# A change to a kernel

A Trainium2 kernel in Tile. Each change is traced through the code before it is run; then its result is given, and at the end why.

## The inputs

From the reference program:

~~~python
D_MODEL = 1024
BATCH = 1
SEQ = 1024
DEPTH = 2
N_MEM = 256
N_EVEN = (DEPTH + 1) // 2
N_ODD = DEPTH // 2
MIX_WIDTH = D_MODEL
EPS = 1e-6
MLA_HEADS = 8
MLA_NOPE = 64
MLA_ROPE = 32
MLA_V = 64
MLA_Q_RANK = 256
MLA_KV_RANK = 128
ROPE_THETA = 10000.0
Q_BLOCK = 128
GLA_HEADS = 4
GLA_DK = 64
GLA_DV = 128
GLA_GATE_RANK = 16
GLA_TAU = 16.0
GLA_CHUNK = 64
MLSTM_HEADS = 4
MLSTM_DH = MIX_WIDTH // MLSTM_HEADS
MLSTM_CONV = 4
MLSTM_CHUNK = 64
XATTN_HEADS = 4
XATTN_DH = D_MODEL // XATTN_HEADS
D_FF = 4 * D_MODEL
EVEN_SPLITS = (MLA_Q_RANK, MLA_KV_RANK, MLA_ROPE, GLA_HEADS * GLA_DK, GLA_HEADS * GLA_DK,
               GLA_HEADS * GLA_DV, GLA_GATE_RANK, GLA_HEADS * GLA_DV)
EVEN_IN = sum(EVEN_SPLITS)
EVEN_OUT = MLA_HEADS * MLA_V + GLA_HEADS * GLA_DV
kernel_name = "hybrid_mla_gla_mlstm_sandwich_trunk"
~~~

The reference program's inputs, by name, type and shape:

~~~text
x: float32 [1, 1024, 1024]
mem: float32 [1, 256, 1024]
positions: int32 [1, 1024]
g_mix_pre: float32 [2, 1024]
g_mix_post: float32 [2, 1024]
g_xattn_pre: float32 [2, 1024]
g_xattn_post: float32 [2, 1024]
g_mem: float32 [2, 1024]
g_ffn_pre: float32 [2, 1024]
g_ffn_post: float32 [2, 1024]
ev_w_in: float32 [1, 1024, 1968]
ev_g_q: float32 [1, 256]
ev_w_uq: float32 [1, 256, 768]
ev_g_kv: float32 [1, 128]
ev_w_ukv: float32 [1, 128, 1024]
ev_w_gate: float32 [1, 16, 256]
ev_b_gate: float32 [1, 256]
ev_g_gla: float32 [1, 128]
ev_w_out: float32 [1, 1024, 1024]
od_w_in: float32 [1, 1024, 2048]
od_conv_w: float32 [1, 4, 1024]
od_conv_b: float32 [1, 1024]
od_w_q: float32 [1, 4, 256, 256]
od_w_k: float32 [1, 4, 256, 256]
od_w_v: float32 [1, 4, 256, 256]
od_w_gates: float32 [1, 3072, 8]
od_b_gates: float32 [1, 8]
od_g_hnorm: float32 [1, 1024]
od_skip: float32 [1, 1024]
od_w_out: float32 [1, 1024, 1024]
xa_w_q: float32 [2, 1024, 1024]
xa_w_k: float32 [2, 1024, 1024]
xa_w_v: float32 [2, 1024, 1024]
xa_w_o: float32 [2, 1024, 1024]
ffn_w1: float32 [2, 1024, 4096]
ffn_w2: float32 [2, 4096, 1024]
~~~

## The kernel

This version passes the check below. Parts that the changes do not touch are left out, as marked.

~~~python
import math
from contextlib import ExitStack, contextmanager
import concourse.bass as bass
import concourse.tile as tile
from concourse import mybir
F32 = mybir.dt.float32
F32R = mybir.dt.float32r
I32 = mybir.dt.int32
U8 = mybir.dt.uint8
AF = mybir.ActivationFunctionType
ALU = mybir.AluOpType
AX = mybir.AxisListType
P = 128
D = 1024
S = 1024
NT = S // P
HALF = 512
EPS = 1e-6
NEG = -1.0e30
LEVELS = (64, 32, 16, 8, 4, 2, 1)
STAGES = ("mem", "mix0", "xa0", "ffn0", "mix1", "xa1", "ffn1")
UNITS = 45
RAW = 3
SIDE = (1, 3, 5, 7, 9, 11, 13)
def half_cols(half):
    return slice(half * HALF, half * HALF + HALF)
def tok_cols(i):
    return slice((i % 4) * P, (i % 4) * P + P)
class Stream:
    def __init__(self, k, srcs, ahead, lo_eng="dve"):
        self.k, self.srcs, self.ahead, self.lo_eng = k, list(srcs), ahead, lo_eng
        self.got, self.n = [], 0
    def fill(self, upto):
        while len(self.got) < min(upto, len(self.srcs)):
            self.got.append(self.k.fetch(self.srcs[len(self.got)], self.lo_eng))
    def next(self):
        self.fill(self.n + 1 + self.ahead)
        r = self.got[self.n]
        self.got[self.n] = None
        self.n += 1
        return r
class Trunk:
    def __init__(self, tc, T, out, stages=STAGES):
        self.tc, self.nc, self.T, self.out = tc, tc.nc, T, out
        self.stages = stages
    def u(self, shape, dt=F32, name="u"):
        return self.up.tile(shape, dt, tag="u", name=name)
    def sm(self, shape, dt=F32, name="s", bufs=2):
        return self.sp.tile(shape, dt, tag=name, name=name, bufs=bufs)
    def t2(self):
        return self.sm([P, 512], name="t2", bufs=3)
    def p1(self, name="p1"):
        return self.pp1.tile([P, 512], F32, tag="p1", name=name)
    def p2(self, name="p2"):
        return self.pp2.tile([P, 2, 512], F32, tag="p2", name=name)
    def parts(self, shape, name):
        return self.u(shape, F32R, name + "h"), self.u(shape, F32R, name + "l")
    @contextmanager
    def psum(self, n1, n2):
        PS = bass.MemoryType.PSUM
        with ExitStack() as es:
            if n1:
                self.pp1 = es.enter_context(self.tc.tile_pool(name=f"ps1_{self.npool}", bufs=n1, space=PS, reuse_waits="tile"))
            if n2:
                self.pp2 = es.enter_context(self.tc.tile_pool(name=f"ps2_{self.npool}", bufs=n2, space=PS, reuse_waits="tile"))
            self.npool += 1
            yield
    def const(self, name):
        src = self.T[name]
        t = self.cp.tile(list(src.shape), F32, name="c_" + name)
        self.nc.sync.dma_start(t, src)
        return t
    def dram(self, name, shape):
        return self.dp.tile(shape, F32, tag=name, name=name)
    def split(self, hi, lo, src, hi_eng="act", lo_eng="dve"):
        nc = self.nc
        if hi_eng == "act":
            nc.scalar.activation(hi, src, AF.Copy)
        elif hi_eng == "dve":
            nc.vector.tensor_copy(hi, src)
        else:
            nc.gpsimd.tensor_copy(hi, src)
        e = nc.vector if lo_eng == "dve" else nc.gpsimd
        e.tensor_tensor(lo, src, hi.bitcast(F32), ALU.subtract)
    def acc3(self, out, terms):
        n = len(terms)
        for i, ((lh, ll), (rh, rl)) in enumerate(terms):
            self.nc.tensor.matmul(out, lh, rh, start=i == 0, stop=False)
            self.nc.tensor.matmul(out, lh, rl, start=False, stop=False)
            self.nc.tensor.matmul(out, ll, rh, start=False, stop=i == n - 1)
    def fetch(self, src, lo_eng="dve"):
        raw = self.rp.tile([P, 1024], F32, tag="raw", name="raw")
        self.nc.sync.dma_start(raw, src)
        hi, lo = self.parts([P, 1024], "w")
        self.split(hi, lo, raw, "act", lo_eng)
        return hi, lo
    def stream_of(self, sub):
        T, l = self.T, int(sub[-1])
        if sub[:2] == "xa":
            return Stream(self, [T["xa_w_q"][l, j] for j in range(8)], 1)
        if sub[:3] == "ffn":
            return Stream(self, [T["ffn_w1" if k == "u" else "ffn_w2"][l, j] for k, j in self.ffn_order()], 3)
        if l == 0:
            return Stream(self, [T["w_in0"][j] for j in (4, 5, 6, 7, 0)] + [T["w_gvr"][j] for j in range(8)] + [T["w_in0"][j] for j in (1, 2, 3)], 3)
        return Stream(self, [T["w_in1"][j] for j in range(16)], 2)
    def prefetch(self, n):
        if self.after is not None:
            self.W = self.stream_of(self.after)
            self.W.fill(n)
    def take(self, sub):
        W = self.W or self.stream_of(sub)
        self.W = None
        return W
    def rstd(self, dst, src):
        self.nc.gpsimd.tensor_scalar(dst, src, EPS, None, ALU.add)
        self.nc.gpsimd.tensor_tensor(dst, dst, self.mhalf[:dst.shape[0], :dst.shape[-1]], ALU.pow)
    def bcast_row(self, row):
        return row.broadcast_to([P, row.shape[-1]])
    def load_gain(self, row):
        g = self.u([P, D], F32, "gain")
        self.nc.sync.dma_start(g, self.bcast_row(row))
        return g
    def hn_tiles(self, half):
        if self.hn[half] is None:
            self.hn[half] = [self.parts([P, 2, HALF], "hn") for _ in range(4)]
    def hn_rhs(self, k, half):
        h, l = self.hn[half][k // 2]
        return h[:, k % 2, :], l[:, k % 2, :]
    def hn_lhs(self, k, i):
        h, l = self.hn[i // 4][k // 2]
        return h[:, k % 2, tok_cols(i)], l[:, k % 2, tok_cols(i)]
    def transpose_hn(self, hn, i):
        nc = self.nc
        self.hn_tiles(i // 4)
        for g in range(2):
            ps = self.p1("tp")
            for q in range(4):
                k = 4 * g + q
                nc.tensor.transpose(ps[:, q * P:(q + 1) * P], hn[:, k * P:(k + 1) * P], self.ident)
            v = ps.rearrange("p (a c) -> p a c", c=P)
            for q in range(2):
                h, l = self.hn[i // 4][2 * g + q]
                self.split(h[:, :, tok_cols(i)], l[:, :, tok_cols(i)], v[:, 2 * q:2 * q + 2, :])
    def norm_pre(self, h, gpre, hn=None):
        nc = self.nc
        st = self.sm([P, 2], name="st", bufs=6)
        hn = self.u([P, D], F32, "hn") if hn is None else hn
        nc.scalar.activation(hn, h, AF.Square, scale=1.0 / 32, accum_out=st[:, 0:1])
        self.rstd(st[:, 1:2], st[:, 0:1])
        nc.vector.scalar_tensor_tensor(hn, h, st[:, 1:2], gpre, ALU.mult, ALU.mult)
        return hn
    def open_tail(self):
        self.hn = [None, None]
        return [None if g is None else self.load_gain(g) for g in self.g_rows]
    def tail(self, i, y, gpost, gpre):
        nc = self.nc
        st = self.sm([P, 2], name="st", bufs=6)
# ... lines 158 to 169 left out
    def flush(self, keep=0):
        while len(self.late) > keep:
            self.late.pop(0)()
    def side(self, n=1):
        for _ in range(n):
            if self.memory is not None and next(self.memory, None) is None:
                self.memory = None
    def out_proj(self, ops, ws):
        ps = self.p2("op")
# ... lines 179 to 190 left out
    def feature_major(self, w, half, name):
        ps = self.p1(name)
        self.acc3(ps, [(tuple(x[:, k * P:(k + 1) * P] for x in w), self.hn_rhs(k, half)) for k in range(8)])
        return ps
    def logsig(self, dst, src, bias, tmp):
        nc = self.nc
        nc.scalar.activation(tmp, src, AF.Abs, bias=bias)
        nc.scalar.activation(tmp, tmp, AF.Exp, scale=-1.0)
        nc.scalar.activation(tmp, tmp, AF.Ln, bias=1.0)
        nc.vector.tensor_scalar(dst, src, bias, 0.0, ALU.add, ALU.min)
        nc.gpsimd.tensor_tensor(dst, dst, tmp, ALU.subtract)
    def silu(self, dst, src, tmp):
        nc = self.nc
        nc.vector.tensor_scalar(tmp, src, -80.0, None, ALU.max)
        nc.scalar.activation(tmp, tmp, AF.Exp, scale=-1.0)
        nc.scalar.activation(tmp, tmp, AF.Ln, bias=1.0)
        nc.scalar.activation(tmp, tmp, AF.Exp, scale=-1.0)
        nc.vector.tensor_tensor(dst, src, tmp, ALU.mult)
    def run(self):
        tc = self.tc
        self.npool, self.W, self.late = 0, None, []
        with tc.tile_pool(name="const", bufs=1) as self.cp, \
             tc.tile_pool(name="small", bufs=2) as self.sp, \
             tc.tile_pool(name="units", bufs=UNITS) as self.up, \
             tc.tile_pool(name="raw", bufs=RAW) as self.rp, \
             tc.tile_pool(name="dram", bufs=1, space=bass.MemoryType.DRAM) as self.dp:
            self.body()
    def body(self):
        nc, T = self.nc, self.T
        st = self.stages
        subs = [s for s in st if s != "mem"]
        hs = [T["x"]] + [self.dram(f"h{j}", [S, D]) for j in range(len(subs) - 1)] + [self.out]
        names = {"mix": ("g_mix_pre", "g_mix_post"), "xa": ("g_xattn_pre", "g_xattn_post"), "ffn": ("g_ffn_pre", "g_ffn_post")}
        def gain(sub, post):
            return T[names[sub[:-1]][post]][int(sub[-1]):int(sub[-1]) + 1, :]
        self.ident = self.const("ident")
        self.mhalf = self.cp.tile([P, 8], F32, name="mhalf")
        nc.gpsimd.memset(self.mhalf, -0.5)
        self.eps = self.cp.tile([P, 1], F32, name="eps")
        nc.gpsimd.memset(self.eps, EPS)
        self.hn = [None, None]
        self.after = subs[0]
        if "mix0" not in st:
            nc.scalar.preload_act_table_set("natural_log_exp_and_others")
        with self.psum(4, 2):
            gpre = []
            def norm_x(i):
                if not gpre:
                    gpre.append(self.load_gain(gain(subs[0], 0)))
                h = self.u([P, D], F32, "h")
                nc.sync.dma_start(h, T["x"][i * P:(i + 1) * P, :])
                self.transpose_hn(self.norm_pre(h, gpre[0]), i)
            for i in range(NT):
                if i < 4:
                    norm_x(i)
                else:
                    self.late.append(lambda i=i: norm_x(i))
            self.prefetch(3)
            self.memory = self.mem_kv() if "mem" in st else None
        for n, sub in enumerate(subs):
            self.after = None if sub == subs[-1] else subs[n + 1]
            self.g_rows = (gain(sub, 1), None if self.after is None else gain(self.after, 0))
            self.src, self.dst = hs[n], hs[n + 1]
            l = int(sub[-1])
            if sub == "mix0":
                self.mix0()
            elif sub == "mix1":
                self.mix1()
            elif sub[:2] == "xa":
                self.xattn(l)
            else:
                self.ffn(l)
    @staticmethod
    def ffn_order():
        order = [("u", 0), ("u", 1)]
        for j in range(2, 32, 2):
            order += [("u", j), ("u", j + 1), ("d", j - 2), ("d", j - 1)]
        return order[:-1] + [("d", 29), ("d", 30), ("d", 31)]
    def ffn(self, l):
        nc = self.nc
        with self.psum(4, 2):
            W = self.take(f"ffn{l}")
# ... lines 273 to 287 left out
            def down(js, tails=None):
                ws = [W.next() for _ in js]
                hs = [hid.pop(j) for j in js]
                for i in range(NT):
                    c = slice(i * P, (i + 1) * P)
                    y = self.out_proj(lambda k: (hs[k][0][:, c], hs[k][1][:, c]), ws)
                    self.flush(2)
                    if not acc or len(acc) <= i:
                        acc.append(self.u([P, D], F32, "acc"))
                        nc.vector.tensor_copy(acc[i], y)
                    else:
                        nc.vector.tensor_tensor(acc[i], acc[i], y, ALU.add)
                    if tails:
                        if i == NT - 1:
                            del ws[:], hs[:]
                        if i == 0:
                            self.prefetch(3)
                        self.tail(i, acc[i], *tails)
                        acc[i] = None
            up([0, 1])
            for j in range(2, 32, 2):
                up([j, j + 1])
                down([j - 2, j - 1] if j < 30 else [28])
            down([29, 30, 31], self.open_tail())
    def mem_kv(self):
        nc, T = self.nc, self.T
        layers = sorted({int(s[-1]) for s in self.stages if s[:2] == "xa"})
        self.kv = {}
        for l in layers:
            kv = self.dram(f"kv{l}", [4, P, 1024])
            g = self.load_gain(T["g_mem"][l:l + 1, :])
            W = Stream(self, [T["xa_w_k"][l, j] for j in range(8)] + [T["xa_w_v"][l, j] for j in range(8)], 2, "pool")
            mt = [self.parts([P, 4, 256], "mt") for _ in range(2)]
            for m in range(2):
                t = self.u([P, D], F32, "mem")
                nc.sync.dma_start(t, T["mem"][m * P:(m + 1) * P, :])
                n = self.norm_pre(t, g)
                del t
                for gq in range(2):
                    ps = self.p1("tp")
                    for q in range(4):
                        k = 4 * gq + q
                        nc.tensor.transpose(ps[:, q * P:(q + 1) * P], n[:, k * P:(k + 1) * P], self.ident)
                    c = slice(m * P, m * P + P)
                    self.split(mt[gq][0][:, :, c], mt[gq][1][:, :, c], ps.rearrange("p (a c) -> p a c", c=P))
            del n
            yield True
            def mem(k, c=slice(None)):
                return tuple(x[:, k % 4, c] for x in mt[k // 4])
            for head in range(4):
                kt = self.u([P, 512], F32, "kt")
                ps = self.p1("kp").rearrange("p (a b) -> p a b", b=256)
                for e in range(2):
                    w = W.next()
                    self.acc3(ps[:, e, :], [(tuple(x[:, k * P:(k + 1) * P] for x in w), mem(k)) for k in range(8)])
                nc.scalar.activation(kt, ps.rearrange("p a b -> p (a b)"), AF.Copy)
                nc.sync.dma_start(kv[head, :, :512], kt)
                yield True
            for head in range(4):
                kt = self.u([P, 512], F32, "kt")
                ps = self.p1("vp").rearrange("p (a b) -> p a b", b=256)
                w = [W.next() for _ in range(2)]
                for m in range(2):
                    self.acc3(ps[:, m, :], [(mem(k, slice(m * P, m * P + P)), tuple(x[:, k % 4 * 256:k % 4 * 256 + 256] for x in w[k // 4])) for k in range(8)])
                del w
                nc.scalar.activation(kt, ps.rearrange("p a b -> p (a b)"), AF.Copy)
                nc.sync.dma_start(kv[head, :, 512:], kt)
                if head == 3:
                    self.kv[l] = kv
                yield True
    def xattn(self, l):
        nc, T = self.nc, self.T
        sc = 1.0 / 16
        W = self.take(f"xa{l}")
        ws, q, oT, pend = [], {}, {}, {}
        def proj(head, half):
            qh, ql = self.parts([P, 2, HALF], "q")
            for e in range(2):
                j = 2 * head + e
                if len(ws) <= j:
                    ws.append(W.next())
                ps = self.feature_major(ws[j], half, "q")
                self.split(qh[:, e, :], ql[:, e, :], ps)
                if half == 1:
                    ws[j] = None
            q[head, half] = (qh, ql)
        def scores(head, half):
            qh, ql = q.pop((head, half))
            kv = self.fetch(self.kv[l][head])
            st = self.sm([P, 16], name="stx", bufs=4)
            pt = self.u([P, 4, 256], F32, "prob")
            for ii in range(2):
                ps = self.p1("sc").rearrange("p (a b) -> p a b", b=256)
                for a in range(2):
                    c = slice((2 * ii + a) * P, (2 * ii + a + 1) * P)
                    self.acc3(ps[:, a, :], [((qh[:, e, c], ql[:, e, c]), tuple(x[:, e * 256:e * 256 + 256] for x in kv)) for e in range(2)])
                w = slice(2 * ii, 2 * ii + 2)
                nc.vector.tensor_reduce(st[:, w], ps, AX.X, ALU.max, negate=True)
                nc.gpsimd.tensor_scalar(st[:, 4 + 2 * ii:6 + 2 * ii], st[:, w], sc, None, ALU.mult)
                for a in range(2):
                    i = 2 * ii + a
                    nc.scalar.activation(pt[:, i, :], ps[:, a, :], AF.Exp, bias=st[:, 4 + i:5 + i], scale=sc, accum_out=st[:, 8 + i:9 + i])
                nc.vector.reciprocal(st[:, 12 + 2 * ii:14 + 2 * ii], st[:, 8 + 2 * ii:10 + 2 * ii])
                for a in range(2):
                    i = 2 * ii + a
                    nc.gpsimd.tensor_scalar(pt[:, i, :], pt[:, i, :], st[:, 12 + i:13 + i], None, ALU.mult)
            pend[head, half] = (pt, kv)
        def values(head, half):
            pt, kv = pend.pop((head, half))
            ph, pl = self.parts([P, 2, HALF], "pt")
            for m in range(2):
                ps = self.p1("pT")
                for i in range(4):
                    nc.tensor.transpose(ps[:, i * P:(i + 1) * P], pt[:, i, m * P:(m + 1) * P], self.ident)
                self.split(ph[:, m, :], pl[:, m, :], ps)
            oh, ol = self.parts([P, 2, HALF], "o")
            for e in range(2):
                ps = self.p1("pv")
                self.acc3(ps, [(tuple(t[:, 512 + m * 256 + e * P:][:, :P] for t in kv), (ph[:, m, :], pl[:, m, :])) for m in range(2)])
                self.split(oh[:, e, :], ol[:, e, :], ps)
            oT[head, half] = (oh, ol)
        def out(i):
            c = tok_cols(i)
            y = self.out_proj(lambda k: tuple(t[:, k % 2, c] for t in oT[k // 2, i // 4]), wo)
            if i == NT - 1:
                del wo[:]
                oT.clear()
                self.prefetch(3)
            if i > 3:
                self.flush(max(1, 6 - i))
            self.tail(i, y, *tails)
# ... lines 419 to 439 left out
    def rope_tables(self):
        nc, T = self.nc, self.T
# ... lines 442 to 473 left out
        self.tc.add_manual_dep(pre.ins, last.ins.name, mybir.DependencyInfo(mybir.DependencyClass.NoSync, mybir.DependencyReason.DATA), reason="table set")
    def mix0(self):
        nc, T = self.nc, self.T
# ... lines 477 to 481 left out
        lmask = self.cp.tile([P, len(LEVELS), P], U8, name="lmask")
# ... lines 483 to 486 left out
        ggla = self.cp.tile([P, P], F32, name="ggla")
        nc.sync.dma_start(ggla, self.bcast_row(T["g_gla"]))
        ones = self.cp.tile([P, P], F32, name="ones")
        nc.gpsimd.memset(ones, 1.0)
        W = self.take("mix0")
# ... lines 492 to 494 left out
        def four(x):
            return bass.AP(x.tensor, x.offset, [list(x.ap[0]), [0, 2], [0, 2], [1, P]])
        def heads(x):
            return x.rearrange("p r (a b) -> p r a b", b=P)
        with self.psum(4, 2):
            QK = [self.u([P, 2, 2, 256], F32, "qk") for _ in range(4)]
# ... lines 501 to 535 left out
        def tok(i, ws, ps):
            for k in range(8):
                lh, ll = self.hn_lhs(k, i)
                wh, wl = ws[k // 2]
                c = half_cols(k % 2)
                mm(ps, lh, wh[:, c], start=k == 0, stop=False)
                mm(ps, lh, wl[:, c], start=False, stop=False)
                mm(ps, ll, wh[:, c], start=False, stop=k == 7)
        def sel(t, c, off, aps):
            a = t[:, c % 2, :, :]
            return bass.AP(a.tensor, a.offset + off, [list(a.ap[0])] + aps)
        def gram(lhs, rhs):
            g = self.p2("gr")
            for hd in range(4):
                b, p = hd % 2, hd // 2
                r, w = slice(64 * b, 64 * b + 64), slice(p * P, p * P + P)
                mm(g[:, b, w], lhs[r, w], rhs[r, w], start=True, stop=True)
            return heads(g[:, :, 0:256])
        with self.psum(2, 3):
# ... lines 555 to 558 left out
            def gate(c):
                ps = self.p1("r")
                tok(c, wr, ps)
                srg = front[c][:, 0, :]
                self.silu(srg, ps, self.t2())
                s4 = srg.rearrange("p (a b) -> p a b", b=P)
                nc.gpsimd.tensor_tensor(s4, s4, ggla.unsqueeze(1).broadcast_to([P, 4, P]), ALU.mult)
            def intra(c):
                front[c] = self.u([P, 2, 512], F32, "gbuf")
                at = front[c][:, 1, :].rearrange("p (r x) -> p r x", r=2)
                qk, b = QK[c // 2], Bu[c // 2]
                kc, qc = qk[:, c % 2, 0, :], qk[:, c % 2, 1, :]
                nc.vector.tensor_tensor(heads(at), gram(kc, qc), four(self.ident), ALU.mult)
                lev = [self.u([P, 4, 256], F32, "lev") for _ in range(2)]
                for li, h in enumerate(LEVELS):
                    nb = 256 // (2 * h)
                    pat = [[2 * h, nb], [256 + h, 2], [1, h]]
                    e = lev[li // 4][:, li % 4, :]
                    ev = e.rearrange("p (n t h) -> p n t h", t=2, h=h)
                    nc.gpsimd.tensor_tensor(ev, sel(b, c, 0, pat), sel(b, c, h - 1, [[2 * h, nb], [256, 2], [0, h]]), ALU.subtract)
                    nc.scalar.activation(e, e, AF.Exp, scale=1.0 / 16)
                    nc.vector.tensor_tensor(ev, ev, sel(qk, c, 0, pat), ALU.mult)
                    nc.vector.copy_predicated(heads(at), four(lmask[:, li, :]), gram(e, e))
            def inter(c):
# ... lines 583 to 598 left out
                if c < NT - 1:
# ... lines 600 to 608 left out
                    for hd in range(4):
                        r0, p = 64 * (hd % 2), hd // 2
                        mm(sp[r0:r0 + 64, p * P:(p + 1) * P], kt[:, hd * 64:hd * 64 + 64], v[:, hd * P:(hd + 1) * P], start=True, stop=True)
                    for p in range(2):
                        w = slice(p * P, p * P + P)
                        if c:
                            nc.vector.scalar_tensor_tensor(St[c % 2][:, p, :], St[(c - 1) % 2][:, p, :], eb[:, p * P + 127:p * P + 128], sp[:, w], ALU.mult, ALU.add)
                        else:
                            nc.vector.tensor_copy(St[0][:, p, :], sp[:, w])
                sq, stt = self.t2(), self.sm([P, 8], name="stg")
                nc.scalar.activation(sq.rearrange("p (r x) -> p r x", r=2), o[:, :, 0:256], AF.Square, scale=128.0 ** -0.5)
                nc.vector.tensor_reduce(stt[:, 0:4], sq.rearrange("p (a b) -> p a b", b=P), AX.X, ALU.add)
                self.rstd(stt[:, 4:8], stt[:, 0:4])
                for hd in range(4):
# ... lines 623 to 631 left out
            def latent_in(j):
                w = W.next()
                t = self.u([P, S], F32, "lat")
                for half in range(2):
                    ps = self.feature_major(w, half, "in")
                    nc.scalar.activation(t[:, half_cols(half)], ps, AF.Copy)
                nc.sync.dma_start(lat[j], t)
            def latent(src, gain, n):
                part = []
                for j in src:
                    part.append(self.u([P, S], F32, "lat"))
                    nc.sync.dma_start(part[-1], lat[j])
                res = [self.parts([P, S], "lat") for _ in part]
                for half in range(2):
# ... lines 646 to 652 left out
                    nc.scalar.activation(rs, ps, AF.Ln, bias=self.eps)
                    nc.scalar.activation(rs, rs, AF.Exp, scale=-0.5)
                    for a, x in enumerate(part):
                        nc.vector.scalar_tensor_tensor(x[:, c], x[:, c], gain[:, a:a + 1], rs, ALU.mult, ALU.mult)
                        self.split(res[a][0][:, c], res[a][1][:, c], x[:, c])
                return res
            def rope():
                t = [self.u([P, S], F32, "rope") for _ in range(2)]
                for a in range(2):
                    nc.sync.dma_start(t[a], self.rope[a])
                return t
            def rope_keys():
                pe, kr = self.u([P, S], F32, "pe"), self.u([P, S], F32, "kr")
                nc.sync.dma_start(pe, lat[0])
                cs, sn = rope()
                nc.vector.tensor_tensor(pe[0:32, :], pe[0:32, :], cs[0:32, :], ALU.mult)
                nc.vector.tensor_tensor(pe[32:64, :], pe[32:64, :], sn[32:64, :], ALU.mult)
                nc.scalar.activation(kr[0:32, :], pe[32:64, :], AF.Copy)
                nc.vector.tensor_tensor(kr[64:96, :], pe[0:32, :], kr[0:32, :], ALU.add)
                for b in range(2):
                    self.split(kk[b][0][64:96, :], kk[b][1][64:96, :], kr[64:96, :], lo_eng="pool")
            intra(0)
            gv = [self.u([P, 2, 512], F32, "gv") for _ in range(4)]
            for i in range(NT):
                ps = self.p1("gv")
                tok(i, wv, ps)
                nc.scalar.activation(gv[i // 2][:, i % 2, :], ps, AF.Copy)
            del wv
            wr = [W.next() for _ in range(4)]
            for c in range(NT):
                if c < NT - 1:
                    intra(c + 1)
                gate(c)
                if c < 3:
                    latent_in(c + 1)
                elif c < 5:
                    self.side(2)
                elif c == 5:
                    kn = latent((3,), gkv, 128)[0]
                elif c == 6:
                    qn = latent((1, 2), gq, 256)
                else:
                    kk = [self.parts([96, S], "k") for _ in range(2)]
                    rope_keys()
                inter(c)
            del wr, QK, Bu, gS, St, gv
        self.hn = [None, None]
        with self.psum(4, 2):
# ... lines 701 to 709 left out
            def uq(grp, t, half):
                ps = self.p1("uq")
                self.acc3(ps, [(tuple(w[:, t * 256 + k * P:t * 256 + k * P + P] for w in wuq[grp]), tuple(x[:, half_cols(half)] for x in qn[k])) for k in range(2)])
                return ps
            def group(grp):
# ... lines 715 to 717 left out
                for half in range(2):
# ... lines 719 to 721 left out
                    nc.vector.tensor_tensor(x[:, c], uq(grp, 0, half), cs[:, c], ALU.mult)
                    nc.gpsimd.tensor_tensor(x[:, c], x[:, c], t2, ALU.add)
                qpe[grp] = self.parts([P, S], "qpe")
                self.split(*qpe[grp], x, lo_eng="pool")
                V[grp] = [self.parts([P, 4, 256], "V") for _ in range(2)]
                for i in range(NT):
                    ps = self.p1("V")
                    t = slice(i * P, (i + 1) * P)
# ... lines 730 to 746 left out
            def pair_k(pair):
                for half in range(2):
                    c = half_cols(half)
                    ps = self.p1("uk")
                    w = slice(pair * P, pair * P + P)
                    self.acc3(ps, [(tuple(x[:, w] for x in wkv), tuple(x[:, c] for x in kn))])
                    for b in range(2):
                        self.split(kk[b][0][0:64, c], kk[b][1][0:64, c], ps[64 * b:64 * b + 64, :])
            def scores(pair, b, r):
                N = 256 * (r + 1)
# ... lines 757 to 761 left out
                for a in range(2):
                    i = 2 * r + a
                    if r > 1:
                        pt = self.u([P, 1024], F32, "prob")
                    elif not a:
                        pt = self.u([P, 2, 512], F32, "prob")
                    t = slice(i * P, (i + 1) * P)
                    ps = self.p2("sc")
                    v = ps[:, 0:nch, 0:w]
                    for n in range(nch):
                        kc = slice(n * w, n * w + w)
                        last = n == nch - 1
                        mm(ps[:, n, 0:w], qh[:, t], kh[:, kc], start=True, stop=False)
                        mm(ps[:, n, 0:w], qh[:, t], kl[:, kc], start=False, stop=False)
                        mm(ps[:, n, 0:w], ql[:, t], kh[:, kc], start=False, stop=not last)
                        if last:
                            mm(ps[:, n, w - 256:w], unit, cmask[:, a, :], start=False, stop=True)
                    st = self.sm([P, 4], name="sta", bufs=6)
                    nc.vector.tensor_reduce(st[:, 0:1], v, AX.XY, ALU.max, negate=True)
                    nc.gpsimd.tensor_scalar(st[:, 1:2], st[:, 0:1], asc, None, ALU.mult)
                    p = pt[:, 0:N] if r > 1 else pt[:, a, 0:N]
                    nc.scalar.activation(p.rearrange("p (a b) -> p a b", a=nch), v, AF.Exp, bias=st[:, 1:2], scale=asc, accum_out=st[:, 2:3])
                    nc.vector.reciprocal(st[:, 3:4], st[:, 2:3])
                    nc.vector.tensor_scalar(p, p, st[:, 3:4], None, ALU.mult)
                    pts.append(p)
                probs[pair, b, r] = pts
            def turn(pair, b, r):
                pts = probs.pop((pair, b, r))
                probs[pair, b, r] = xs = []
                for jp in range(r + 1):
                    tp = self.p1("pT").rearrange("p (j a q) -> p j a q", j=2, a=2)
                    for jj in range(2):
                        for a in range(2):
                            nc.tensor.transpose(tp[:, jj, a, :], pts[a][:, (2 * jp + jj) * P:(2 * jp + jj + 1) * P], self.ident)
                    x = self.u([P, 2, 2, 256], F32R, "pTs")
                    self.split(x[:, 0], x[:, 1], tp.rearrange("p j a q -> p j (a q)"))
                    xs.append(x)
            def values(pair, b, r):
                xs = probs.pop((pair, b, r))
                vc = slice((2 * pair + b) % 4 * 64, (2 * pair + b) % 4 * 64 + 64)
                for half in range(2):
                    if (pair // 2, half) not in aT:
                        aT[pair // 2, half] = self.parts([P, 2, HALF], "aT")
                po = self.p1("pv")
                for j in range(2 * r + 2):
                    x, jj = xs[j // 2], j % 2
                    vh, vl = (t[:, j % 4, vc] for t in V[pair // 2][j // 4])
                    mm(po[0:64, :256], vh, x[:, 0, jj, :], start=j == 0, stop=False)
                    mm(po[0:64, :256], vh, x[:, 1, jj, :], start=False, stop=False)
                    mm(po[0:64, :256], vl, x[:, 0, jj, :], start=False, stop=j == 2 * r + 1)
                ah, al = aT[pair // 2, r // 2]
                w = slice((r % 2) * 256, (r % 2) * 256 + 256)
                self.split(ah[64 * b:64 * b + 64, pair % 2, w], al[64 * b:64 * b + 64, pair % 2, w], po[0:64, :256])
            seq = [(pair, b, r) for pair in range(4) for b in range(2) for r in range(4)]
            for n, (pair, b, r) in enumerate(seq):
                if n % 16 == 0:
                    group(pair // 2)
                if n % 8 == 0:
                    pair_q(pair)
                    pair_k(pair)
                scores(*seq[n])
                if n % 16 in SIDE:
                    self.side()
                if n > 1:
                    values(*seq[n - 2])
                if n:
                    turn(*seq[n - 1])
            values(*seq[-2])
            turn(*seq[-1])
            values(*seq[-1])
            del kk, kn, qn, wkv, cm, cmr, cmask, unit
            for d in (wuq, qpe, V, qs, probs):
                d.clear()
        with self.psum(4, 2):
            wo = [self.fetch(T["w_out0"][k]) for k in range(8)]
            tails = self.open_tail()
            for i in range(NT):
                c = tok_cols(i)
                g, gh = self.u([P, 4, P], F32, "g"), self.u([P, 2, 4, P], F32R, "gT")
                nc.sync.dma_start(g.rearrange("p a b -> p (a b)"), gd[i])
                self.split(gh[:, 0], gh[:, 1], g)
                def ops(k):
                    if k >= 4:
                        return gh[:, 0, k - 4, :], gh[:, 1, k - 4, :]
                    t = aT[k // 2, i // 4]
                    return t[0][:, k % 2, c], t[1][:, k % 2, c]
                y = self.out_proj(ops, wo)
                self.flush(1)
                if i == NT - 1:
                    del wo[:]
                    aT.clear()
                    self.prefetch(3)
                self.tail(i, y, *tails)
    def mix1(self):
        nc, T = self.nc, self.T
        mm = nc.tensor.matmul
        cw, cb = self.const("conv_w"), self.const("conv_b")
        gh, skip = self.const("g_hnorm"), self.const("skip")
        bgt = self.const("b_gates")
        tmask = self.const("tmask")
        W = self.take("mix1")
        qd, kd, xd, zd = (self.dram(n, [NT, P, 8, P]) for n in ("qd", "kd", "xd", "zd"))
        vd = self.dram("vd", [NT, P, 4, 256])
        def put(dst, half, head, t):
            for e in range(2):
                nc.sync.dma_start(dst[4 * half:4 * half + 4, :, 2 * head + e, :].rearrange("c p t -> p c t"),
                                  t[:, e, :].rearrange("p (c t) -> p c t", t=P))
        with self.psum(6, 1):
# ... lines 870 to 873 left out
            def weights(head):
                wv, wT = self.u([P, 1024], F32, "wvraw"), self.u([P, 2, 512], F32, "wqkT")
                nc.sync.dma_start(wv, T["w_v"][head])
                nc.sync.dma_start(wT.rearrange("p a b -> p (a b)"), T["w_qkT"][head])
                wqk = self.fetch(T["w_qk"][head])
                x = self.u([P, 2, 512], F32R, "wvs")
                wvs = (x[:, 0], x[:, 1])
                self.split(wvs[0], wvs[1], wv[:, :512])
                fold = self.u([36, 2, 256], F32, "fold")
                for a in range(2):
                    ps = self.p1("fold")
                    srcs = [(2, wv[:, 512:])] if a else [(0, wT[:, 0, :]), (1, wT[:, 1, :])]
                    ops = [(m, w, et) for m, w in srcs for et in range(2)]
                    for i, (m, w, et) in enumerate(ops):
                        mm(ps[:36, :256], wg[:, head * 6 + m * 2 + et, :], w[:, et * 256:et * 256 + 256], start=i == 0, stop=i == len(ops) - 1)
                    nc.scalar.activation(fold[:, a, :], ps[:36, :256], AF.Copy)
                ps = self.p1("foldT")
                for a in range(2):
                    for dt in range(2):
                        nc.tensor.transpose(ps[:, (2 * a + dt) * 36:(2 * a + dt) * 36 + 36], fold[:, a, dt * P:(dt + 1) * P], self.ident[:36, :36])
                gf = self.u([P, 2, 4, 36], F32R, "gf")
                self.split(gf[:, 0], gf[:, 1], ps[:, :144].rearrange("p (a b) -> p a b", b=36))
                return wqk, wvs, gf
            def front(head):
                w2 = [W.next() for _ in range(2)]
                xm = [self.u([P, S + 3], F32, "xm") for _ in range(2)]
                for e in range(2):
                    nc.gpsimd.memset(xm[e][:, 0:3], 0.0)
                xs, xcs = {}, {}
                for half in range(2):
                    if half:
                        self.flush()
                    h0 = half * HALF
                    xs[half] = self.parts([P, 2, HALF], "xm")
                    xc = self.u([P, 2, HALF], F32, "xc")
                    for e in range(2):
                        j = 2 * head + e
                        ps = self.feature_major(w2[e], half, "xm")
                        x = xm[e][:, 3 + h0:3 + h0 + HALF]
                        nc.scalar.activation(x, ps, AF.Copy)
                        self.split(xs[half][0][:, e, :], xs[half][1][:, e, :], x, lo_eng="pool")
                        y = xc[:, e, :]
                        nc.vector.tensor_scalar(y, xm[e][:, h0:h0 + HALF], cw[:, j, 0:1], cb[:, j:j + 1], ALU.mult, ALU.add)
                        for tap in range(1, 4):
                            nc.vector.scalar_tensor_tensor(y, xm[e][:, h0 + tap:h0 + tap + HALF], cw[:, j, tap:tap + 1], y, ALU.mult, ALU.add)
                        self.silu(y, y, self.t2())
                    xcs[half] = xc
                heads[head] = (weights(head), xs, xcs)
            def back(head):
                (wqk, wvs, gf), xs, xcs = heads.pop(head)
                for half in range(2):
                    c = half_cols(half)
                    xc = xcs[half]
                    xh, xl = self.parts([P, 2, HALF], "xc")
                    self.split(xh, xl, xc)
                    for e in range(2):
                        j = 2 * head + e
                        nc.gpsimd.tensor_scalar(xc[:, e, :], xc[:, e, :], skip[:, j:j + 1], None, ALU.mult)
                    put(xd, half, head, xc)
                    ps = self.p1("gates")
                    self.acc3(ps[:36, :], [((gf[:, 0, e, :], gf[:, 1, e, :]), (xh[:, e, :], xl[:, e, :])) for e in range(2)]
                              + [((gf[:, 0, 2 + e, :], gf[:, 1, 2 + e, :]), tuple(x[:, e, :] for x in xs[half])) for e in range(2)])
                    if head == 0:
                        nc.scalar.activation(gacc[:, c], ps[:36, :], AF.Copy)
                    else:
                        nc.vector.tensor_tensor(gacc[:, c], ps[:36, :], gacc[:, c], ALU.add)
                    for m, dst in ((0, qd), (1, kd)):
                        t = self.u([P, 2, HALF], F32, "qkt")
                        for e in range(2):
                            ps = self.p1("qk")
                            self.acc3(ps, [(tuple(w[:, m * 512 + k * 256 + e * P:m * 512 + k * 256 + e * P + P] for w in wqk), (xh[:, k, :], xl[:, k, :])) for k in range(2)])
                            nc.scalar.activation(t[:, e, :], ps, AF.Copy, scale=1.0 if m else 1.0 / 16)
                        put(dst, half, head, t)
                    t = self.u([P, 4, 256], F32, "vt")
# ... lines 948 to 960 left out
            R = self.u([P, S], F32, "R")
            nc.gpsimd.memset(R, 0.0)
            reset = self.u([4, S], F32, "reset")
            nc.sync.dma_start(reset, T["reset1"])
            row = [self.u([4, S], F32, f"row{i}") for i in range(5)]
            ig, lf, m, b, tmp = row
            def chunks(t):
                return t.rearrange("p (c t) -> p c t", t=P)
            nc.scalar.activation(tmp, gacc[32:36, :], AF.Abs, bias=bgt[32:36, :])
            nc.scalar.activation(tmp, tmp, AF.Exp, scale=-1.0)
            nc.scalar.activation(tmp, tmp, AF.Ln, bias=1.0)
            nc.vector.tensor_scalar(lf, gacc[32:36, :], bgt[32:36, :], 0.0, ALU.add, ALU.min)
            nc.vector.tensor_scalar(ig, gacc[0:4, :], bgt[0:4, :], None, ALU.add)
            nc.vector.tensor_tensor(lf, lf, tmp, ALU.subtract)
            nc.vector.tensor_tensor_scan(m, lf, ig, 0.0, ALU.add, ALU.max)
            nc.vector.tensor_tensor_scan(b, reset, lf, 0.0, ALU.mult, ALU.add)
            x, y = lf, ig
            nc.vector.tensor_tensor(x, b, m, ALU.subtract)
            nc.vector.tensor_tensor(y, ig, b, ALU.subtract)
            mp, xe = self.sm([4, 8], name="mp", bufs=1), self.sm([4, 8], name="xe", bufs=1)
            nc.gpsimd.memset(mp, 0.0)
            nc.vector.tensor_copy(mp[:, 1:8], chunks(m)[:, 0:7, P - 1])
            nc.vector.tensor_copy(xe, chunks(x)[:, :, P - 1])
            nc.vector.tensor_copy(R[0:4, :], y)
            nc.scalar.activation(R[32:36, :], m, AF.Exp, scale=-1.0)
            nc.vector.tensor_tensor(chunks(tmp), chunks(y), xe.unsqueeze(2).broadcast_to([4, 8, P]), ALU.add)
            nc.scalar.activation(R[64:68, :], tmp, AF.Exp)
            nc.vector.tensor_tensor(chunks(b), chunks(x), mp.unsqueeze(2).broadcast_to([4, 8, P]), ALU.add)
            nc.scalar.activation(b, b, AF.Exp)
            xu = self.dram("xu", [NT, 2, 4, P])
            nc.sync.dma_start(xu[:, 0].rearrange("c h t -> h c t"), chunks(x))
            nc.sync.dma_start(xu[:, 1].rearrange("c h t -> h c t"), chunks(b))
            del row, ig, lf, m, b, tmp, x, y, gacc, reset
            for head in range(4):
                w2 = [W.next() for _ in range(2)]
                for half in range(2):
                    sz = self.u([P, 2, HALF], F32, "sz")
                    for e in range(2):
                        ps = self.feature_major(w2[e], half, "z")
                        self.silu(sz[:, e, :], ps, self.t2())
                    put(zd, half, head, sz)
            del w2, sz
        self.hn = [None, None]
        mT = {}
        with self.psum(8, 0):
            C = [self.u([P, 2, 257], F32, "C") for _ in range(4)]
            ch = {}
            def within(c):
                qc, kc = self.u([P, 8, P], F32, "qc"), self.u([P, 8, P], F32, "kc")
                va = self.u([P, 4, 257], F32, "va")
                bx = self.u([P, 2, 4, P], F32, "bx")
                nc.sync.dma_start(kc.rearrange("p a b -> p (a b)"), kd[c].rearrange("p a b -> p (a b)"))
                nc.sync.dma_start(qc.rearrange("p a b -> p (a b)"), qd[c].rearrange("p a b -> p (a b)"))
                nc.sync.dma_start(bx.rearrange("p a h t -> p (a h t)"), self.bcast_row(xu[c:c + 1].rearrange("c a h t -> c (a h t)")))
                nc.sync.dma_start(va[:, :, 0:256], vd[c])
                nc.gpsimd.memset(va[:, :, 256:257], 1.0)
                ps = self.p1("Rt")
                nc.tensor.transpose(ps[:, 0:P], R[:, c * P:(c + 1) * P], self.ident)
                cl = self.sm([P, 3, 4], name="cl", bufs=3)
                nc.scalar.activation(cl, ps[:, 0:96].rearrange("p (a b) -> p a b", b=32)[:, :, 0:4], AF.Copy)
                ew = self.u([P, 4, P], F32, "ew")
                for h in range(4):
                    nc.vector.scalar_tensor_tensor(ew[:, h, :], bx[:, 0, h, :], cl[:, 0, h:h + 1], tmask, ALU.add, ALU.add)
                nc.scalar.activation(ew, ew, AF.Exp)
                ps = self.p1("S").rearrange("p (a b) -> p a b", b=P)
                for h in range(4):
                    for e in range(2):
                        mm(ps[:, h, :], kc[:, 2 * h + e, :], qc[:, 2 * h + e, :], start=e == 0, stop=e == 1)
                nc.vector.tensor_tensor(ew, ew, ps, ALU.mult)
                if c:
                    q4 = qc.rearrange("p (h e) t -> p h e t", e=2)
                    nc.gpsimd.tensor_tensor(q4, q4, bx[:, 1].unsqueeze(2).broadcast_to([P, 4, 2, P]), ALU.mult)
                kw = None
                if c < NT - 1:
                    kw = self.u([P, 4, 256], F32, "kw")
                    for hh in range(2):
                        ps = self.p1("kT")
                        for a in range(4):
                            nc.tensor.transpose(ps[:, a * P:(a + 1) * P], kc[:, 4 * hh + a, :], self.ident)
                        for a in range(2):
                            h = 2 * hh + a
                            nc.scalar.activation(kw[:, h, :], ps[:, a * 256:a * 256 + 256], AF.Copy, scale=cl[:, 2, h:h + 1])
                ch[c] = (qc, va, bx, cl, ew, kw)
            def across(c):
                qc, va, bx, cl, ew, kw = ch.pop(c)
                xg, zg = self.u([P, 8, P], F32, "xg"), self.u([P, 8, P], F32, "zg")
                for t, src in ((xg, xd), (zg, zd)):
                    nc.sync.dma_start(t.rearrange("p a b -> p (a b)"), src[c].rearrange("p a b -> p (a b)"))
                st = self.sm([P, 4, 8], name="stm1")
                bn = self.sm([P, 4, 6], name="bn")
                hb = self.u([P, D], F32, "hb")
                for h in range(4):
                    ps = self.p1("num")
                    mm(ps[:, 0:257], ew[:, h, :], va[:, h, :], start=True, stop=c == 0)
                    if c:
                        for e in range(2):
                            mm(ps[:, 0:257], qc[:, 2 * h + e, :], C[h][:, e, :], start=False, stop=e == 1)
                    nc.vector.bn_stats(bn[:, h, :], ps[:, 0:256])
                    nc.vector.bn_aggr(st[:, h, 0:2], bn[:, h, :])
                    w = st[:, h, 2:3]
                    s = st[:, h, 3:4]
                    nc.vector.tensor_reduce(w, ps[:, 256:257], AX.X, ALU.max, apply_absolute_value=True)
                    nc.vector.tensor_tensor(w, w, cl[:, 1, h:h + 1], ALU.max)
                    nc.vector.reciprocal(w, w)
                    nc.vector.tensor_tensor(s, st[:, h, 1:2], w, ALU.mult)
                    nc.vector.tensor_scalar(s, s, w, EPS, ALU.mult, ALU.add)
                    nc.gpsimd.tensor_tensor(s, s, self.mhalf[:, 0:1], ALU.pow)
                    nc.vector.tensor_tensor(s, s, w, ALU.mult)
                    nc.vector.tensor_scalar(hb[:, h * 256:h * 256 + 256], ps[:, 0:256], st[:, h, 0:1], s, ALU.subtract, ALU.mult)
                if c < NT - 1:
                    for h in range(4):
                        for e in range(2):
                            ps = self.p1("C")
                            mm(ps[:, 0:257], kw[:, h, e * P:e * P + P], va[:, h, :], start=True, stop=True)
                            if c:
                                nc.vector.scalar_tensor_tensor(C[h][:, e, :], C[h][:, e, :], bx[:, 1, h, P - 1:P], ps[:, 0:257], ALU.mult, ALU.add)
# ... lines 1077 to 1106 left out
def pack(inputs):
    import numpy as np
    f = {k: np.asarray(v) for k, v in inputs.items()}
    def fm(w):
        K, N = w.shape
        return np.ascontiguousarray(w.reshape(K // P, P, N // P, P).transpose(2, 1, 0, 3).reshape(N // P, P, K))
    def km(w):
        return np.ascontiguousarray(w.reshape(w.shape[0] // P, P, w.shape[1]))
    def cols(v):
        return np.ascontiguousarray(v.reshape(-1, P).T)
    A = {}
# ... lines 1118 to 1130 left out
    def swap(t):
        return np.concatenate([t[..., 16:], t[..., :16]], axis=-1)
# ... lines 1133 to 1141 left out
        grp.append(np.concatenate([a.reshape(2, P, P).transpose(1, 0, 2).reshape(P, 256) for a in t], axis=1))
# ... lines 1143 to 1152 left out
    A["inv_freq"] = np.tile(inv, 8)[:, None]
    A["rope_sign"] = np.tile(np.repeat(np.float32([-1, 1]), 16), 4)[:, None]
# ... lines 1155 to 1164 left out
    def blk(w):
        return w.reshape(2, P, 256).transpose(1, 0, 2).reshape(P, 512)
# ... lines 1167 to 1181 left out
    A["reset1"] = np.tile(rs[:4], (1, 8))
# ... lines 1183 to 1186 left out
def kernel(**inputs):
# ... lines 1188 to 1190 left out
    A = pack(inputs)
    nc = bacc.Bacc("TRN2", target_bir_lowering=False, num_devices=1)
    arrays = {f"in_{k}_dram": v for k, v in A.items()}
    T = {k: nc.dram_tensor(f"in_{k}_dram", v.shape, mybir.dt.from_np(v.dtype), kind="ExternalInput").ap() for k, v in A.items()}
    out = nc.dram_tensor("out_0_dram", (S, D), F32, kind="ExternalOutput").ap()
# ... lines 1196 to 1200 left out
~~~

## The check

Each version is built for the chip and then run in the instruction-level simulator with its race detector on. The run must end, and the outputs must be finite and agree with the reference within bounds. A version can fail by a data race, a semaphore race, a deadlock, NaN or inf, wrong values, a read of memory that it has not written, or a refusal by the build. The simulator fills memory that was never written with NaN and refuses most reads of bytes that still belong to an earlier tile. Tile gives a tile its slot at its first write; tiles of one tag take their slots in the order in which the code first writes them, while other ready work may be reordered; a deadlock over slots is found when the kernel is built. The race detector takes semaphore waits and drains, with what follows from them, as order. Queue order serves between TensorE's matmuls and transposes, except in the row-tile case below; on another engine it does not order a compute instruction's write after an earlier compute instruction's read, whatever the distance. It also counts as data races, when nothing orders them, two engines on one PSUM bank and 32-partition quadrant, reads included; two matmuls from different row tiles of one tiling mode into one bank and quadrant; and two Pool instructions in which different Q7 cores both read or both write the same 16 partitions, the cores being counted from each operand's start partition. A wait on an engine's compute instruction covers its earlier compute instructions. Most reads of SBUF or PSUM bytes last written under another tensor's name are refused, padding included.

## Change 1, to the kernel above

~~~diff
--- before.py
+++ after.py
@@ -19,9 +19,10 @@
 NEG = -1.0e30
 LEVELS = (64, 32, 16, 8, 4, 2, 1)
 STAGES = ("mem", "mix0", "xa0", "ffn0", "mix1", "xa1", "ffn1")
-UNITS = 45
+UNITS = 46
 RAW = 3
-SIDE = (1, 3, 5, 7, 9, 11, 13)
+VT = 3
+SIDE = (1, 3, 4, 5, 7, 9, 10, 11, 13)
 def half_cols(half):
     return slice(half * HALF, half * HALF + HALF)
 def tok_cols(i):
@@ -233,20 +234,22 @@
         if "mix0" not in st:
             nc.scalar.preload_act_table_set("natural_log_exp_and_others")
         with self.psum(4, 2):
-            gpre = []
+            gpre = self.load_gain(gain(subs[0], 0))
+            hs0 = [self.u([P, D], F32, "h") for _ in range(NT)]
+            for i in range(4):
+                nc.sync.dma_start(hs0[i], T["x"][i * P:(i + 1) * P, :])
             def norm_x(i):
-                if not gpre:
-                    gpre.append(self.load_gain(gain(subs[0], 0)))
-                h = self.u([P, D], F32, "h")
-                nc.sync.dma_start(h, T["x"][i * P:(i + 1) * P, :])
-                self.transpose_hn(self.norm_pre(h, gpre[0]), i)
+                if i < 4:
+                    nc.sync.dma_start(hs0[i + 4], T["x"][(i + 4) * P:(i + 5) * P, :])
+                self.transpose_hn(self.norm_pre(hs0[i], gpre), i)
+                hs0[i] = None
             for i in range(NT):
                 if i < 4:
                     norm_x(i)
                 else:
                     self.late.append(lambda i=i: norm_x(i))
             self.prefetch(3)
-            self.memory = self.mem_kv() if "mem" in st else None
+            self.kv, self.memory = {}, self.mem_kv() if "mem" in st else None
         for n, sub in enumerate(subs):
             self.after = None if sub == subs[-1] else subs[n + 1]
             self.g_rows = (gain(sub, 1), None if self.after is None else gain(self.after, 0))
@@ -312,7 +315,6 @@
     def mem_kv(self):
         nc, T = self.nc, self.T
         layers = sorted({int(s[-1]) for s in self.stages if s[:2] == "xa"})
-        self.kv = {}
         for l in layers:
             kv = self.dram(f"kv{l}", [4, P, 1024])
             g = self.load_gain(T["g_mem"][l:l + 1, :])
@@ -323,6 +325,7 @@
                 nc.sync.dma_start(t, T["mem"][m * P:(m + 1) * P, :])
                 n = self.norm_pre(t, g)
                 del t
+                yield True
                 for gq in range(2):
                     ps = self.p1("tp")
                     for q in range(4):
@@ -671,9 +674,10 @@
                 nc.vector.tensor_tensor(kr[64:96, :], pe[0:32, :], kr[0:32, :], ALU.add)
                 for b in range(2):
                     self.split(kk[b][0][64:96, :], kk[b][1][64:96, :], kr[64:96, :], lo_eng="pool")
-            intra(0)
             gv = [self.u([P, 2, 512], F32, "gv") for _ in range(4)]
             for i in range(NT):
+                if i == VT:
+                    intra(0)
                 ps = self.p1("gv")
                 tok(i, wv, ps)
                 nc.scalar.activation(gv[i // 2][:, i % 2, :], ps, AF.Copy)
@@ -826,6 +830,7 @@
                     values(*seq[n - 2])
                 if n:
                     turn(*seq[n - 1])
+            self.side(99)
             values(*seq[-2])
             turn(*seq[-1])
             values(*seq[-1])
@@ -896,9 +901,7 @@
                 return wqk, wvs, gf
             def front(head):
                 w2 = [W.next() for _ in range(2)]
-                xm = [self.u([P, S + 3], F32, "xm") for _ in range(2)]
-                for e in range(2):
-                    nc.gpsimd.memset(xm[e][:, 0:3], 0.0)
+                xm = [self.u([P, S], F32, "xm") for _ in range(2)]
                 xs, xcs = {}, {}
                 for half in range(2):
                     if half:
@@ -909,13 +912,14 @@
                     for e in range(2):
                         j = 2 * head + e
                         ps = self.feature_major(w2[e], half, "xm")
-                        x = xm[e][:, 3 + h0:3 + h0 + HALF]
+                        x = xm[e][:, h0:h0 + HALF]
                         nc.scalar.activation(x, ps, AF.Copy)
                         self.split(xs[half][0][:, e, :], xs[half][1][:, e, :], x, lo_eng="pool")
                         y = xc[:, e, :]
-                        nc.vector.tensor_scalar(y, xm[e][:, h0:h0 + HALF], cw[:, j, 0:1], cb[:, j:j + 1], ALU.mult, ALU.add)
-                        for tap in range(1, 4):
-                            nc.vector.scalar_tensor_tensor(y, xm[e][:, h0 + tap:h0 + tap + HALF], cw[:, j, tap:tap + 1], y, ALU.mult, ALU.add)
+                        nc.vector.tensor_scalar(y, x, cw[:, j, 3:4], cb[:, j:j + 1], ALU.mult, ALU.add)
+                        for d in range(1, 4):
+                            lo = 0 if half else d
+                            nc.vector.scalar_tensor_tensor(y[:, lo:], xm[e][:, h0 + lo - d:h0 + HALF - d], cw[:, j, 3 - d:4 - d], y[:, lo:], ALU.mult, ALU.add)
                         self.silu(y, y, self.t2())
                     xcs[half] = xc
                 heads[head] = (weights(head), xs, xcs)
@@ -1007,7 +1011,7 @@
             ch = {}
             def within(c):
                 qc, kc = self.u([P, 8, P], F32, "qc"), self.u([P, 8, P], F32, "kc")
-                va = self.u([P, 4, 257], F32, "va")
+                va = self.rp.tile([P, 4, 257], F32, tag="raw", name="va")
                 bx = self.u([P, 2, 4, P], F32, "bx")
                 nc.sync.dma_start(kc.rearrange("p a b -> p (a b)"), kd[c].rearrange("p a b -> p (a b)"))
                 nc.sync.dma_start(qc.rearrange("p a b -> p (a b)"), qd[c].rearrange("p a b -> p (a b)"))
~~~

### Trace

1. Hunks in order.
 - `UNITS = 46`, `VT = 3`, `SIDE` gains 4 and 10: one more slot of tag "u", more `side()` calls.
 - `body`: `gpre` becomes a tile loaded at once; `hs0` lists eight [P, D] tiles of tag "u"; DMAs of x move four tiles ahead; `hs0[i] = None` drops each. `self.kv = {}` moves from `mem_kv` to here.
 - `mem_kv`: a `yield True` after `del t` in the `m` loop.
 - `mix0`: `intra(0)` moves into the `gv` loop at `i == VT`; `self.side(99)` follows the `seq` loop.
 - `front`: `xm` shrinks to [P, S], the Pool memset goes, the convolution taps are re-indexed.
 - `within`: `va` moves from tag "u" to tag "raw" (3 slots).

2. x loads. `nc.sync.dma_start(hs0[i], ...)` writes tiles 0 to 3 before any norm. `norm_x(0)` loads `hs0[4]` from rows 4·128 to 5·128; `norm_x(3)` loads `hs0[7]` from rows 896 to 1024. The late closures i = 4..7 enter with `i < 4` false, so they load nothing and read tiles already loaded under the same names. Could `hs0[i] = None` drop a tile that is still needed? Index i is read only by `norm_pre(hs0[i], gpre)` in the line before. The DMA-to-activation order is a dependency on the tile, which Tile tracks. `gpre` is passed as a tile now, and `load_gain` writes all [P, D] before use.

3. Slots for this. At the end of the first loop the live units are gain 1, `hs0[4..7]` 4, the first hn half 8, and `prefetch(3)` 6: 19 of 46. When mix0 flushes the late entries, hn reaches 16, with QK 4, stream about 8, the h tiles shrinking from 4, one hn temporary and the gain: about 34, plus Bu 4 gives 38. Lines 501 to 535 are left out, so the rest there cannot be added. The printed ones stay clear of 46.

4. `self.kv, self.memory = {}, self.mem_kv() if "mem" in st else None`. The conditional binds to the second element only, so `self.kv` is always a dict. The generator body only stores `self.kv[l] = kv`, which now finds that dict.

5. Yield count. Per layer there are now 2 + 1 + 4 + 4 = 11 yields, 22 in all. Calls: `side(2)` at c = 3 and c = 4 gives 4; `SIDE` has 9 entries met in two rounds of 16, giving 18; total 22. So the last `yield` is reached at n = 29, with `self.kv[1]` set just before it. `side(99)` then takes the generator to its end: `next(self.memory, None)` returns None, `self.memory` becomes None, and the remaining calls do nothing. Both kv tensors exist before xattn, and every call falls inside an open `psum` pool with `p1`.

6. What lives over the new yield? `n`, `g` and the mt parts. After c = 3 (two nexts): m = 0 is transposed, m = 1 is normed; live are n 1, g 1 and at most 4 mt slots, 6. The old code had K head 0 done there: g 1, mt 4, kt 1, w 2, two stream entries ahead 4, 12. So it falls. The read of `n` after the yield is the same Python local with no rebinding between, and `del n` still follows the loop.

7. The later rounds. K heads 1 to 3 fall at n = 1, 3, 4; V heads at 5, 7, 9, 10; layer 2 opens at 11 and 13, its mt ends at 17, K at 19, 20, 21, 23, V at 25, 26, 27, 29. The state after a K call is 12 units, after V0 or V1 it is 10. At n = 16, where `group(1)` runs, the new figure is 6 against the old 12. At n = 24 it is 12 against the old 10, with `turn` of r = 3 holding 7 prob units. The old code met 12 with those same 7 at n = 20 (`turn(seq[19])`, r = 3), when both `aT` halves of the second group were already being written by values(18). The increase at n = 24 is therefore at most whatever `pair_q(3)` keeps, which is left out, and one slot was added. No deadlock follows from printed lines.

8. `intra(0)` at i = 3. Units by then: `gv[0]` and `gv[1]` are written (i = 0..2), then front 1 and lev 2: 5. Formerly the end of the `gv` loop stood at front 1 + gv 4 = 5, so the peak is level. `gate(0)` and `inter(0)` read `front[0]` after the loop, so it exists. `intra` takes only `p2` from three slots, each `gram` consumed by the next Vector instruction, and the `gv` loop takes only `p1`; no bank is shared. `wv` and the W stream are not touched by `intra`.

9. Convolution. The old y[t] was cb + Σ cw[tap]·x[t − 3 + tap]. With d = 3 − tap the new scalars are `cw[:, j, 3:4]` for d = 0, then 2:3, 1:2, 0:1. Half 0, d = 3: out `y[:, 3:]`, width 509; in `xm[e][:, 0:509]`, width 509. d = 1: 511 and `0:511`. Half 1, d = 3: `lo = 0`, in `xm[e][:, 509:1021]`, width 512, straddling columns written in half 0 and just now; both were written by the ACT copy under the name `xm`. Columns 0 to d − 1 in half 0 skip a zero contribution, as the zero prefix did. No unwritten column is read, since columns 512 and up are touched only when half is 1. Operands are fp32 starting at partition 0, so alignment and quadrants are legal. Updating y in place keeps identical addresses for output and in1.

10. Does `silu` or `split` see another region? `x = xm[e][:, h0:h0 + HALF]` is the copied block exactly, so `split` is unchanged in meaning. The Pool split reads x while DVE reads it, and both are reads of SBUF.

11. `va` in "raw". [P, 4, 257] fp32 is 4112 bytes, so raw slots grow from 4096 to 4128 padded. The DMA writes columns 0:256 of each head and the Pool memset column 256, so all 1028 elements are written under this name before `across` reads `va[:, h, :]`. Fetch raws in the same slots are read only by their own splits, and Tile's release orders the reuse. 

12. Can three slots jam? A va is held from within(c) to the last state matmul of across(c). The W stream of mix1 is finished by the z loop (16 entries: 8 in `front`, 8 there). Later fetches hold a raw slot only until their split. One chunk ahead means two va live and one slot free for fetches; even three would fit. The loop that calls `within` and `across` is left out, and nothing printed holds more than that.

13. Space. The "u" maximum falls from 4112 (4128 padded) to 4096: 45·4128 = 185760 becomes 46·4096 = 188416, +2656; raw adds 3·32 = 96. Growth is 2752 bytes. Const and small tiles are partly left out, so the total cannot be formed; the growth is small, as the wide tiles paid for part of the new slot.

14. Weighing. No new access lacks a writer or an order; the indices hold at both ends. The riskiest new access is `va` in the three-slot raw pool, closed by each holder ending with its last reader in `across`. Remaining doubt lies in unit pressure at n = 24 and in the SBUF total, both resting on left-out lines. The forecast is a pass.

Verdict before the run: it passes the check (chance of passing: 81 in 100).

### Result

The version passed the check.

## Why change 1 passed

A near version deadlocked:

~~~text
DeadlockException: Deadlock detected!
Tile wh_6877 (needed by I-6879, InstActivation from kernel.py::79) is waiting for a slot of tag 'u' of pool 'units' (bufs=46); all of that tag's slots are held by hn_6554, hn_6659, hnh_6171, hnh_6173, hnh_6175, hnh_6177, hnh_6527, hnh_6529, hnh_6531, hnh_6533, hnl_6172, hnl_6174, hnl_6176, hnl_6178, hnl_6528, hnl_6530, hnl_6532, hnl_6534, mth_4005, mth_4007, mtl_4006, mtl_4008, qh_6681, qh_6737, qh_6805, ql_6682, ql_6738, ql_6806, wh_5620, wh_5626, wh_6642, wh_6648, wh_6654, wh_6741, wh_6774, wh_6809, wh_6842, wl_5621, wl_5627, wl_6643, wl_6649, wl_6655, wl_6742, wl_6775, wl_6810, wl_6843.
[cut]
~~~

From that version to this one:

~~~diff
--- before.py
+++ after.py
@@ -23,5 +23,5 @@
 RAW = 3
 VT = 3
-SIDE = (1, 3, 4, 5, 7, 9, 11, 13)
+SIDE = (1, 3, 4, 5, 7, 9, 10, 11, 13)
 def half_cols(half):
     return slice(half * HALF, half * HALF + HALF)
@@ -831,4 +831,5 @@
                 if n:
                     turn(*seq[n - 1])
+            self.side(99)
             values(*seq[-2])
             turn(*seq[-1])
~~~

The place most likely to break is the number of `side()` calls after the new `yield True` in `mem_kv`. Each layer now yields 2 + 1 + 4 + 4 = 11 times, 22 in all; the kernel before had 9 per layer, and its 4 + 2·7 = 18 calls met 18. Here 4 + 2·9 = 22 calls reach the last value head at n = 29, and `self.side(99)` ends the generator before mix0's last `values` calls.

The near version made 4 + 2·8 = 20 calls, so on this count two value heads of layer 1 were left over. Its message names their inputs among the 46 held slots: four `mt` tiles, and likely the two pairs at `wh_5620` and `wh_5626`, which fits a stream two entries ahead. The other 38 are 18 hn, 6 q and 14 weight tiles, and `wh_6877`, likely the eighth `xa_w_q` tile, finds no slot. The leftover work was likely resumed in left-out lines, since tracing got as far as scheduling.

The deciding rule is in the message: a tile waits while all slots of its tag are held. In this version those eight slots have had their last reader before `xattn` starts. Either differing line alone would probably suffice; not run.

On a chip. No chip run of this version is shown, and a pass in the simulator leaves that open.

The trace in hindsight. Step 5 decided it: 22 yields against 22 calls, then `side(99)`. It closed this for `self.kv`, not for the slots the unfinished generator would hold, which is what the near version ran out of.

Step 7 is false in "after V0 or V1 it is 10": after V1 the near version's message shows 8 for the generator (mt 4, stream 4), with no gain and no kt. Its 12 after a K call likely overcounts in the same way, as do the 6 at n = 16 and step 6's 6 and 12, which count the gain after its last read.

Steps 3, 7, 12 and 13 rested partly on left-out lines. The pass settles the doubts about unit pressure at n = 24 and the SBUF total for the build.

To carry over. When a yield is added to a generator advanced by a fixed schedule of calls, recount yields against calls, and list which slots its unfinished part would carry into the next phase.
